# A change to a kernel

A Trainium2 kernel in Tile. Each change is traced through the code before it is run; then its result is given, and at the end why.

## The inputs

From the reference program:

~~~python
D_MODEL = 1024
BATCH = 1
SEQ = 1024
DEPTH = 1
D_MIX = D_MODEL
D_CONV = D_MIX // 2
CONV_GROUPS = 8
CONV_GROUP_DIM = D_CONV // CONV_GROUPS
CONV_WIDTH = 3
GDN_HEADS = 4
GDN_HEAD_DIM = (D_MIX - D_CONV) // GDN_HEADS
GDN_WIDTH = GDN_HEADS * GDN_HEAD_DIM
GDN_CONV_WIDTH = 4
GDN_CHUNK = 64
D_FF = 2816
NORM_EPS = 1e-6
D_IN_PROJ = 3 * D_CONV + 4 * GDN_WIDTH + 2 * GDN_HEADS
kernel_name = 'hybrid_conv_gdn_macaron'
_drawn_inputs = setup_inputs
def setup_inputs(seed: int = 0) -> dict:
    key = jax.random.key(seed)
    ks = jax.random.split(key, 20)
    nrm = lambda k_, shape, fan_in: jax.random.normal(k_, shape, jnp.float32) * (fan_in ** -0.5)
    gain = lambda k_, shape: 1.0 + 0.05 * jax.random.normal(k_, shape, jnp.float32)
    L = DEPTH
    return {
        'x': jax.random.normal(ks[0], (BATCH, SEQ, D_MODEL), jnp.float32),
        'ffn1_norm': gain(ks[1], (L, D_MODEL)),
        'ffn1_w_in': nrm(ks[2], (L, D_MODEL, 2 * D_FF), D_MODEL),
        'ffn1_w_out': nrm(ks[3], (L, D_FF, D_MODEL), D_FF),
        'mix_norm': gain(ks[4], (L, D_MODEL)),
        'w_mix_in': nrm(ks[5], (L, D_MODEL, D_IN_PROJ), D_MODEL),
        'conv_short_w': nrm(ks[6], (L, CONV_WIDTH, D_CONV), CONV_WIDTH),
        'conv_out_norm': gain(ks[7], (L, D_CONV)),
        'gdn_conv_w': nrm(ks[8], (L, GDN_CONV_WIDTH, 3 * GDN_WIDTH), GDN_CONV_WIDTH),
        'gdn_A_log': jnp.log(jax.random.uniform(ks[9], (L, GDN_HEADS), jnp.float32, 1.0, 16.0)),
        'gdn_dt_bias': 1.0 + 0.1 * jax.random.normal(ks[10], (L, GDN_HEADS), jnp.float32),
        'gdn_out_norm': gain(ks[11], (L, GDN_HEAD_DIM)),
        'w_mix_out': nrm(ks[12], (L, D_MIX, D_MODEL), D_MIX),
        'ffn2_norm': gain(ks[13], (L, D_MODEL)),
        'ffn2_w_in': nrm(ks[14], (L, D_MODEL, 2 * D_FF), D_MODEL),
        'ffn2_w_out': nrm(ks[15], (L, D_FF, D_MODEL), D_FF),
        'final_norm': gain(ks[16], (D_MODEL,)),
    }
def setup_inputs(seed=0):
    import zlib
    import numpy as np
    out = dict(_drawn_inputs(seed))
    spreads = {}
    factors = {'gdn_A_log': 3.363, 'gdn_dt_bias': 8.0, 'gdn_out_norm': 3.82, 'ffn2_norm': 3.404}
    for name, (base, spread) in spreads.items():
        noise = np.random.default_rng([zlib.crc32(name.encode()), seed]).standard_normal(out[name].shape)
        drawn = base * np.exp(spread * noise) if base else spread * noise
        out[name] = __import__('jax').numpy.asarray(drawn.astype(out[name].dtype))
    for name, factor in factors.items():
        out[name] = (out[name] * factor).astype(out[name].dtype)
    return out
~~~

## The kernel

This version passes the check below. Parts that the changes do not touch are left out, as marked.

~~~python
from contextlib import ExitStack
import concourse.bass as bass
import concourse.tile as tile
from concourse import mybir
from concourse._compat import with_exitstack
F32 = mybir.dt.float32
F32R = mybir.dt.float32r
AF = mybir.ActivationFunctionType
ALU = mybir.AluOpType
P = 128
D = 1024
T = 1024
KT = D // P
KH = KT // 2
HALF = 512
NH = T // HALF
# ... lines 17 to 19 left out
HEADS = 4
C = 128
NCH = T // C
CPH = NCH // NH
EPS = 1e-6
SLOTS = 56
RAWS = 8
WBUFS = 7
TEMPS = 16
AHEAD_PREP, AHEAD_LOAD = 4, 9
# ... lines 30 to 35 stand in the diff
C_M1 = C_IDB + BLK
C_MB = C_M1 + BLK
C_IND = C_MB + BLK * len(LEVELS)
C_PN = C_IND + 2
C_PP = C_PN + 8
NCONST = C_PP + 8
# ... lines 42 to 50 left out
def tile_hybrid(
    ctx: ExitStack,
    tc: tile.TileContext,
    xT: bass.AP,
    w1_in: bass.AP,
# ... lines 56 to 58 left out
    w_z: bass.AP,
    w_cv: bass.AP,
    w_mo: bass.AP,
    w2_in: bass.AP,
# ... lines 63 to 66 left out
):
    nc = tc.nc
    PS = bass.MemoryType.PSUM
    const = ctx.enter_context(tc.tile_pool(name="const", bufs=1))
    dram = ctx.enter_context(tc.tile_pool(name="dram", bufs=1, space=bass.MemoryType.DRAM))
    wp = ctx.enter_context(tc.tile_pool(name="wp", bufs=1))
    xp = ctx.enter_context(tc.tile_pool(name="xp", bufs=1))
    def slot(dt, name):
        return xp.tile([P, HALF], dt, name=name, tag="s", bufs=SLOTS)
    def raw_tile(name="raw"):
        return wp.tile([P, HALF], F32, name=name, tag="raw", bufs=RAWS)
    def tt_tile(name):
        return wp.tile([P, HALF], F32, name=name, tag="tt", bufs=4)
    def load(src):
        raw = raw_tile()
        tc.keep_in_program_order(nc.sync.dma_start(out=raw, in_=src))
        return raw
    def split(src, alloc, names=("hi", "lo")):
        hi = alloc(F32R, names[0])
        lo = alloc(F32R, names[1])
        tc.keep_in_program_order(nc.scalar.copy(out=hi, in_=src))
        nc.vector.tensor_tensor(out=lo, in0=src, in1=hi.bitcast(F32), op=ALU.subtract)
        return hi, lo
    def wsplit(src):
# ... lines 91 to 106 stand in the diff
        return scope["ps"].tile([P, 512], F32, name=f"ps_{tag}", tag=tag, bufs=bufs)
    def temp(dt, name):
        return temp4(dt, name)[:, 0:HALF]
    def temp4(dt, name):
        return scope["sb"].tile([P, HALF + 4], dt, name=name, tag="t", bufs=scope["temps"])
    vs = const.tile([P, NVEC], F32, name="vs")
    nc.sync.dma_start(out=vs, in_=vec)
    cs = const.tile([P, NCONST], F32, name="cs")
    early = const.tile([P, 1], F32, name="early")
    nc.vector.memset(early, 0.0)
    nc.scalar.activation(out=early, in_=early, func=AF.Square)
# ... lines 118 to 135 left out
    count, queue = [0], []
    def later(n, f):
        queue.append((count[0] + n, f))
    def tick():
        count[0] += 1
        due = [f for n, f in queue if n <= count[0]]
        queue[:] = [e for e in queue if e[0] > count[0]]
        for f in due:
            f()
# ... lines 145 to 153 left out
    class Norm:
        def __init__(self, hh, bank="ps"):
            self.hh, self.acc, self.rb, self.bank, self.waiting = hh, None, None, bank, []
        def square(self, d, eng=None):
            sq = temp(F32, "sq" if self.acc is not None else "nacc")
            nc.scalar.activation(out=sq, in_=self.hh[d], func=AF.Square)
            if self.acc is not None:
                (eng or nc.gpsimd).tensor_tensor(out=self.acc, in0=self.acc, in1=sq, op=ALU.add)
            else:
                self.acc = sq
        def reduce(self):
            cp = psum(self.bank)
            for b in range(4):
                tc.keep_in_program_order(
# ... lines 168 to 170 left out
            nc.vector.tensor_scalar(out=ms, in0=cp[:, 0:4], scalar1=1.0 / D, scalar2=EPS,
                                    op0=ALU.mult, op1=ALU.add)
            self.rs = const.tile([P, 4], F32, name="rs", tag="rs", bufs=4)
            nc.gpsimd.tensor_tensor(out=self.rs, in0=ms, in1=pneg[:, 0:4], op=ALU.pow)
        def spread(self):
            ps = psum(self.bank)
            for b in range(4):
                tc.keep_in_program_order(
                    nc.tensor.matmul(out=ps[:, b * P:(b + 1) * P], lhsT=self.rs[:, b:b + 1].broadcast_to([P, P]),
                                     rhs=ident, start=True, stop=True))
            self.rb = const.tile([P, HALF], F32, name="rb", tag="rb", bufs=2)
            nc.scalar.copy(out=self.rb, in_=ps)
            for f in self.waiting:
                f()
        def after(self, n, m):
            later(n, self.reduce)
            later(n + m, self.spread)
        def then(self, f):
            if self.rb is None:
                self.waiting.append(f)
            else:
                f()
# ... lines 193 to 199 stand in the diff
            hd_ = self.h[0][d]
            xh = slot(F32R, "xh")
            xl = slot(F32R, "xl")
            nc.scalar.activation(out=xh, in_=hd_, func=AF.Copy, scale=self.gain(d))
# ... lines 204 to 238 stand in the diff
                b["S4"][k] = split(s4, slot)
    class Pair:
        def __init__(self, x, norms, srcs, dest, done):
            self.x, self.norms, self.srcs, self.dest, self.done = x, norms, srcs, dest, done
            self.early, self.r, self.t, self.w = False, {}, {}, {}
        def get(self, *names):
            for n in names:
                row, col_ = int(n[1]) - 1, int(n[2]) - 1
                self.r[n] = load(self.srcs[col_][:, row * HALF:(row + 1) * HALF])
        def ready(self, n, src=None):
            self.w[n] = wsplit(self.r[n] if src is None else src)
        def tsum(self, n, p, q, op):
            self.t[n] = tt_tile(n)
            pool_tt(self.t[n], p, q, op)
            self.ready(n, self.t[n])
        def head1(self, first=None):
            self.early = True
            def run():
# ... lines 257 to 263 stand in the diff
                 lambda: self.ready("B21"), lambda: self.get("B21"))
        def body(self):
            r, t = self.r, self.t
            def blocks(n):
                return self.x.b[n]
            def run_p1():
                self.x_ps = psum()
                prod(self.x_ps, self.w.pop("B11"), blocks("A11"), True)
                self.p1 = temp(F32, "p1")
                nc.vector.tensor_tensor(out=self.p1, in0=self.x_ps, in1=self.norms[0].rb, op=ALU.mult)
            def prep_p6():
                t["T1"] = tt_tile("T1")
# ... lines 276 to 283 stand in the diff
                nc.vector.tensor_tensor(out=self.u2, in0=self.y, in1=self.p1, op=ALU.add)
            def run_p5():
                self.z = psum()
                prod(self.z, self.w.pop("T1"), blocks("S1"), True)
            def run_p7():
                prod(self.y, self.w.pop("T3"), blocks("S3"), False)
                u3 = temp(F32, "u3")
                nc.vector.tensor_tensor(out=u3, in0=self.y, in1=self.p1, op=ALU.add)
                nc.vector.tensor_tensor(out=self.dest("C22"), in0=self.z, in1=u3, op=ALU.add)
                self.done("C22")
            def run_p2():
                if not self.early:
                    prod(self.x_ps, self.w.pop("B21"), blocks("A12"), False)
                nc.vector.tensor_tensor(out=self.dest("C11"), in0=self.x_ps, in1=self.norms[0].rb, op=ALU.mult)
                self.done("C11")
            def run_p4():
                prod(self.y, self.w.pop("T4"), blocks("A22"), False)
                nc.vector.tensor_tensor(out=self.dest("C21"), in0=self.y, in1=self.p1, op=ALU.add)
                self.done("C21")
            def run_p3():
                prod(self.z, self.w.pop("B22"), blocks("S4"), False)
                nc.vector.tensor_tensor(out=self.dest("C12"), in0=self.z, in1=self.u2, op=ALU.add)
                self.done("C12")
            early = self.early
            if not early:
                task(run_p1, lambda: self.ready("B11"), lambda: self.get("B11"))
            task(run_p6, prep_p6, lambda: self.get(*["B11"] * early, "B12", "B22"))
            task(run_p5, lambda: self.ready("T1", t["T1"]))
            task(run_p7, lambda: self.tsum("T3", r["B22"], r["B12"], ALU.subtract))
            task(run_p2, None if early else lambda: self.ready("B21"), lambda: self.get("B21"))
            task(run_p4, lambda: self.tsum("T4", r["B21"], t["T2"], ALU.add))
            task(run_p3, lambda: self.ready("B22"))
    def gate_pair(x, norms, w_in, j, gs, store):
        t = {}
        def dest(n):
            t[n] = temp(F32, "g" + n)
            return t[n]
        def done(n):
            if n in ("C11", "C21"):
                nc.scalar.activation(out=t[n], in_=t[n], func=AF.Silu)
            other = {"C11": "C12", "C12": "C11", "C21": "C22", "C22": "C21"}[n]
            if other in t:
                hf = 0 if n in ("C11", "C12") else 1
                g = t["C12"] if hf == 0 else t["C22"]
                nc.vector.tensor_tensor(out=g, in0=g, in1=t["C21" if hf else "C11"], op=ALU.mult)
                gs[j, hf] = g
# ... lines 330 to 336 stand in the diff
            nc.sync.dma_start(out=g_dr[n][k], in_=g)
        def store(j, hf):
            k = j // 2
            if hf == 0:
                put("A11" if j % 2 == 0 else "A12", k, gs[j, 0])
            elif j % 2:
# ... lines 343 to 358 stand in the diff
        return g_dr
    def ffn_out(acc, g_dr, w_out, t1_done, t2_done):
        tsum = {}
        rows = {"B11": (0, 0), "B12": (0, 1), "B21": (1, 0), "B22": (1, 1)}
        def get(n, k):
            row, c = rows[n]
            return load(w_out[2 * k + row][:, c * HALF:(c + 1) * HALF])
        def step(banks, a, b, k, start):
            r, ops = {}, {}
            def loads():
                r["x"] = load(g_dr[a][k])
                for n in {"T1": (), "T3": (), "nT2": ("B11", "B12", "B22"), "T4": ("B21",)}.get(b, (b,)):
                    r[n] = get(n, k)
            def ready():
                if b == "nT2":
                    for n in ("T1", "nT2", "T3"):
                        tsum[n, k] = slot(F32, n)
                    pool_tt(tsum["T1", k], r["B12"], r["B11"], ALU.subtract)
                    pool_tt(tsum["nT2", k], tsum["T1", k], r["B22"], ALU.subtract)
                    pool_tt(tsum["T3", k], r["B22"], r["B12"], ALU.subtract)
                if b == "T4":
                    t = tsum[b, k] = tsum.pop(("nT2", k))
                    pool_tt(t, t, r["B21"], ALU.add)
                ops["x"] = split(r["x"], temp, ("ghi", "glo"))
                ops["w"] = wsplit(tsum[b, k] if b[0] != "B" else r[b])
            def run():
                x, w = ops["x"], ops["w"]
                if start and k == 0:
                    banks[:] = [psum() for _ in range(KH)]
                for d in range(KH):
# ... lines 389 to 391 left out
        def product(banks, a, b, start, *to, then=None, after=None):
            for k in range(NK):
                step(banks, a, b, k, start)
            def add():
# ... lines 396 to 402 left out
                if after is not None:
                    after()
            task(add)
# ... lines 406 to 408 left out
        product(ba, "nS2", "nT2", False, "C21")
        product(bb, "S4", "B22", True, "C12")
        product(ba, "S1", "T1", False, "C12", "C22", after=t1_done)
        product(bb, "S3", "T3", True, "C21", "C22", then=lambda d: t2_done(d + KH))
        product(ba, "A22", "T4", True, "C21", then=t2_done)
    def scoped(stack, name, temps=0):
        scope["sb"] = stack.enter_context(tc.tile_pool(name=name, bufs=1))
        scope["ps"] = stack.enter_context(tc.tile_pool(name=name + "ps", bufs=1, space=PS))
        scope["temps"] = temps
    def residual(src):
        tiles = [[None] * KT for _ in range(NH)]
        def fill():
            for hf in range(NH):
                for d in range(KT):
                    tiles[hf][d] = slot(F32, "h")
                    nc.sync.dma_start(out=tiles[hf][d], in_=src[hf][d])
        return tiles, fill
    h = [[slot(F32, "h") for d in range(KT)] for hf in range(NH)]
    h_dr = [[dram.tile([P, HALF], F32, name=f"h_dr{hf}{d}") for d in range(KT)] for hf in range(NH)]
    with ExitStack() as stack:
        scoped(stack, "f1", TEMPS)
        x = Blocks(h, "ffn1")
        norms = [Norm(h[hf]) for hf in range(NH)]
        firsts = []
        for d in range(KT):
            nc.sync.dma_start(out=h[0][d], in_=xT[0, d])
# ... lines 435 to 453 stand in the diff
        nm = [Norm(acc[hf]) for hf in range(NH)]
        def t1_done():
            for d in range(KT):
                xm.plain1(d)
# ... lines 458 to 466 stand in the diff
        nc.sync.dma_start(out=wba[:, 0:KT, :], in_=w_ba)
        nc.vector.tensor_tensor(out=wba[:, KT:12, :], in0=wba[:, KH:KT, :], in1=wba[:, 0:KH, :], op=ALU.subtract)
        wba2 = const.tile([P, 12, 16], F32R, name="wba2")
        nc.scalar.copy(out=wba2[:, :, 0:8], in_=wba)
        nc.vector.tensor_tensor(out=wba2[:, :, 8:16], in0=wba, in1=wba2[:, :, 0:8].bitcast(F32), op=ALU.subtract)
        ba = const.tile([P, NCH, 8], F32, name="ba")
        def project_ba(hf):
            pb = psum()
            parts = ([(0, "A11"), (KH, "A12")], [(0, "S1"), (KT, "A22")])[hf]
            steps = [(w0 + k, xm.b[n][k][i]) for w0, n in parts for k in range(KH) for i in range(2)]
            for n, (k, v) in enumerate(steps):
# ... lines 478 to 483 stand in the diff
                                    identity=ident[0:16, 0:16])
            ptv = pt[:, 0:16 * CPH].rearrange("p (c e) -> p c e", e=16)
            bl = const.tile([P, CPH, 8], F32, name="bl", tag="bl", bufs=1)
            nc.vector.tensor_copy(out=bl, in_=ptv[:, :, 8:16])
            bah = ba[:, hf * CPH:(hf + 1) * CPH, :]
            if hf == 0:
                nc.vector.tensor_tensor(out=bl, in0=ptv[:, :, 0:8], in1=bl, op=ALU.add)
# ... lines 491 to 496 stand in the diff
            return ap.rearrange("p (c e) -> p c e", e=HEADS)
        beta = small("beta")
        gcol = small("gcol")
        def gates():
            nc.scalar.activation(out=ch(beta), in_=ba[:, :, 0:4], func=AF.Exp, scale=-1.0)
            nc.vector.tensor_scalar(out=beta, in0=beta, scalar1=1.0, scalar2=None, op0=ALU.add)
            nc.vector.reciprocal(out=beta, in_=beta)
            ya = small("ya")
            nc.vector.tensor_tensor(out=ch(ya), in0=ba[:, :, 4:8],
                                    in1=vs[:, V_DT:V_DT + 4].unsqueeze(1).broadcast_to([P, NCH, HEADS]), op=ALU.add)
            ny = small("ny")
            nc.vector.tensor_scalar(out=ny, in0=ya, scalar1=-1.0, scalar2=None, op0=ALU.mult)
            nc.vector.tensor_tensor(out=ny, in0=ny, in1=ya, op=ALU.min)
            nc.scalar.activation(out=ny, in_=ny, func=AF.Exp)
            ealog = small("ealog", 4)
            nc.scalar.activation(out=ealog, in_=vs[:, V_AL:V_AL + 4], func=AF.Exp)
            ut = small("ut")
            nc.vector.tensor_scalar(out=ut, in0=ny, scalar1=2.0, scalar2=None, op0=ALU.add)
            nc.vector.reciprocal(out=ut, in_=ut)
            nc.vector.tensor_tensor(out=ut, in0=ut, in1=ny, op=ALU.mult)
            s2 = small("s2")
            nc.vector.tensor_tensor(out=s2, in0=ut, in1=ut, op=ALU.mult)
            poly = small("poly")
            nc.vector.tensor_scalar(out=poly, in0=s2, scalar1=1.0 / 15, scalar2=1.0 / 13, op0=ALU.mult, op1=ALU.add)
            for n in (11, 9, 7, 5, 3, 1):
                nc.vector.tensor_tensor(out=poly, in0=poly, in1=s2, op=ALU.mult)
                nc.vector.tensor_scalar(out=poly, in0=poly, scalar1=1.0 / n, scalar2=None, op0=ALU.add)
            nc.vector.tensor_tensor(out=poly, in0=poly, in1=ut, op=ALU.mult)
            nc.vector.tensor_scalar(out=ya, in0=ya, scalar1=0.0, scalar2=None, op0=ALU.max)
            nc.vector.scalar_tensor_tensor(out=gcol, in0=poly, scalar=2.0, in1=ya, op0=ALU.mult, op1=ALU.add)
            nc.vector.tensor_scalar(out=gcol, in0=gcol, scalar1=-1.0, scalar2=None, op0=ALU.mult)
            nc.vector.tensor_tensor(out=ch(gcol), in0=ch(gcol),
                                    in1=ealog.unsqueeze(1).broadcast_to([P, NCH, HEADS]), op=ALU.mult)
        qkv_dr = [[dram.tile([P, HEADS, HALF], F32, name=f"qkv_dr{g}{hf}") for hf in range(NH)] for g in range(3)]
        def conv4(n, hf, us):
# ... lines 532 to 534 left out
            else:
                nc.vector.tensor_copy(out=u[:, 0:3], in_=us[0][:, HALF:HALF + 3])
            acc = temp(F32, "cv")
            wc = V_GC + 4 * n
            nc.scalar.activation(out=acc, in_=u[:, 3:HALF + 3], func=AF.Copy, scale=vcol(wc + 3))
            for i in range(3):
                nc.vector.scalar_tensor_tensor(out=acc, in0=u[:, i:i + HALF], scalar=vcol(wc + i), in1=acc,
                                               op0=ALU.mult, op1=ALU.add)
            nc.scalar.activation(out=acc, in_=acc, func=AF.Silu)
            nc.sync.dma_start(out=qkv_dr[n // HEADS][hf][:, n % HEADS, :], in_=acc)
        def qkv_pair(n):
            us = {}
            def dest(name):
                us[name] = temp4(F32, "u")
                return us[name][:, 3:HALF + 3]
            def done(name):
                i = int(name[2]) - 1
                t1, t2 = (us.get(f"C{hf}{i + 1}") for hf in (1, 2))
                if name[1] == "1":
                    conv4(n + i, 0, [t1])
                    if t2 is not None:
                        conv4(n + i, 1, [t1, t2])
                elif t1 is not None:
# ... lines 558 to 577 stand in the diff
    with ExitStack() as stack:
        scoped(stack, "mx")
        mx = scope["sb"]
        rb1 = nm[0].rb
        a21 = []
        for k in range(KH):
            r = tt_tile("h21")
            nc.sync.dma_start(out=r, in_=h_dr[1][k])
            nc.vector.scalar_tensor_tensor(out=r, in0=r, scalar=xm.gain(k), in1=nm[1].rb, op0=ALU.mult, op1=ALU.mult)
            a21.append(split(r, slot))
        xs_all = [xm.b["A11"] + xm.b["A12"], a21 + xm.b["A22"]]
        ring = {n: [slot(F32R if n == "r0" else F32, n) for _ in range(b)]
# ... lines 590 to 592 left out
        def gt_tile(name, bufs=None):
# ... lines 594 to 599 left out
        def per_head(ps, lhs, rhs, start=True, stop=True):
            for t in range(HEADS):
                sl = slice(t * P, (t + 1) * P)
                nc.tensor.matmul(out=ps[:, sl], lhsT=lhs[:, sl], rhs=rhs[:, sl], start=start, stop=stop)
        def flip(src):
            ps = psum("aux")
            for t in range(HEADS):
                sl = slice(t * P, (t + 1) * P)
                nc.tensor.transpose(out=ps[:, sl], in_=src[:, sl], identity=ident)
# ... lines 609 to 628 left out
        def small_tile(name, bufs=2):
# ... lines 630 to 641 left out
        def build(c):
# ... lines 643 to 695 left out
            at = dec
# ... lines 697 to 772 left out
        def scan(c):
            hf, ts = c // CPH, slice((c % CPH) * C, (c % CPH + 1) * C)
            kg, qg, v, kd, at, y, gl, bk2, qn, qn2 = chunk.pop(c)
# ... lines 776 to 820 left out
            for t in range(HEADS):
                sl = slice(t * P, (t + 1) * P)
                nc.scalar.activation(out=ot[:, sl], in_=po[:, sl], func=AF.Copy, scale=fac[:, t:t + 1])
# ... lines 824 to 827 left out
            for pr_ in range(2):
                nc.sync.dma_start(out=y_dr[1][hf][pr_][:, :, ts], in_=heads(yt)[:, 2 * pr_:2 * pr_ + 2, :])
            yield
        def conv_norm(acc, t, hf):
            sq = mx.tile([P, HALF], F32, name="sq", tag="cs", bufs=3)
            nc.scalar.activation(out=sq, in_=acc, func=AF.Square)
            def reduce():
                pc2 = psum("mm")
# ... lines 836 to 839 left out
                nc.vector.tensor_scalar(out=ms, in0=pc2[:, 0:8], scalar1=1.0 / 64, scalar2=EPS,
                                        op0=ALU.mult, op1=ALU.add)
                rs = mx.tile([P, 8], F32, name="crs", tag="crs", bufs=2)
                nc.gpsimd.tensor_tensor(out=rs, in0=ms, in1=pneg[:, 0:8], op=ALU.pow)
                later(6, lambda: scale(rs))
            def scale(rs):
                rw = mx.tile([P, HALF], F32, name="rw", tag="cs", bufs=3)
                nc.scalar.copy(out=rw.rearrange("p (e i) -> p e i", i=64), in_=along(rs, 64))
                rb = psum("mm")
                for b in range(4):
                    nc.tensor.matmul(out=rb[:, b * P:(b + 1) * P], lhsT=rw[:, b * P:(b + 1) * P],
                                     rhs=ident, start=True, stop=True)
                nc.vector.scalar_tensor_tensor(out=acc, in0=acc, scalar=vcol(V_CO + t), in1=rb,
# ... lines 853 to 868 stand in the diff
                    wk, ks = w[k // KH], slice(k % KH * P, (k % KH + 1) * P)
                    mm3(ps, wk[0][:, ks], wk[1][:, ks], *xs_all[hf][k], k == 0, k == KT - 1)
                    if k < KT - 1:
                        yield
                evac(hf, ps)
                yield
        def z_steps():
            for t in range(HEADS):
                def evac(hf, ps):
                    s = mx.tile([P, HALF], F32, name="s", tag="cs", bufs=3)
                    if hf == 0:
                        nc.vector.tensor_tensor(out=s, in0=ps, in1=rb1, op=ALU.mult)
                    nc.scalar.activation(out=s, in_=ps if hf else s, func=AF.Silu)
                    nc.sync.dma_start(out=z_dr[hf][:, t, :], in_=s)
                yield from unit_steps(evac)
            z_done.append(True)
        def conv_steps():
            rb2 = slot(F32, "rb2")
            nc.gpsimd.tensor_tensor(out=rb2, in0=rb1, in1=rb1, op=ALU.mult)
            for t in range(4):
                ccs, us, accs = [], [], []
                def evac_c(hf, ps):
                    cc = mx.tile([P, HALF], F32, name="cc", tag="cs", bufs=3)
                    if hf == 0:
                        nc.vector.tensor_tensor(out=cc, in0=ps, in1=rb2, op=ALU.mult)
                    else:
                        nc.scalar.copy(out=cc, in_=ps)
                    ccs.append(cc)
                def evac_h(hf, ps):
                    u = mx.tile([P, HALF + 4], F32, name="u", tag="halo", bufs=2)
                    if hf == 0:
                        nc.vector.memset(u[:, 0:2], 0.0)
                    else:
                        nc.vector.tensor_copy(out=u[:, 0:2], in_=us[0][:, HALF:HALF + 2])
                    nc.vector.tensor_tensor(out=u[:, 2:HALF + 2], in0=ps, in1=ccs[hf], op=ALU.mult)
                    us.append(u)
                    wc = V_CS + 3 * t
                    acc = mx.tile([P, HALF], F32, name="acc", tag="acc", bufs=3)
                    nc.scalar.activation(out=acc, in_=u[:, 2:HALF + 2], func=AF.Copy, scale=vcol(wc + 2))
                    for i in range(2):
                        nc.vector.scalar_tensor_tensor(out=acc, in0=u[:, i:i + HALF], scalar=vcol(wc + i), in1=acc,
                                                       op0=ALU.mult, op1=ALU.add)
                    if hf == 0:
                        nc.gpsimd.tensor_tensor(out=acc, in0=acc, in1=rb1, op=ALU.mult)
                    accs.append(acc)
                def evac_b(hf, ps):
                    nc.vector.tensor_tensor(out=accs[hf], in0=ps, in1=accs[hf], op=ALU.mult)
# ... lines 916 to 922 stand in the diff
        rest = others()
        owed = [0.0]
        def pump(n):
            owed[0] += n
            while owed[0] >= 1:
                owed[0] -= 1
                next(rest, None)
        def drive(main, side, n_main, n_side):
            more = side is not None
            for n, _ in enumerate(main):
                pump(n_main)
                if more and n % 2 == 1:
                    more = next(side, 0) is None
                    pump(n_side)
            if side is not None:
                for _ in side:
                    pump(n_side)
        drive(build(0), None, *PACE[0])
        for c in range(1, NCH):
# ... lines 942 to 952 stand in the diff
        norms2 = [Norm(h2[hf]) for hf in range(NH)]
# ... lines 954 to 973 stand in the diff
                    hn = h2[hf][d]
                    nc.vector.tensor_tensor(out=hn, in0=ps, in1=hn, op=ALU.add)
                    if part == 1:
                        if hf == 0:
# ... lines 978 to 991 stand in the diff
        def scale_out(hf):
            for d in range(KT):
                a = acc[hf][d]
                if d % 2 == 0:
                    nc.scalar.activation(out=a, in_=a, func=AF.Copy, scale=vcol(V_N["final"] + d))
                    nc.gpsimd.tensor_tensor(out=a, in0=a, in1=last[hf].rb, op=ALU.mult)
                else:
                    nc.vector.scalar_tensor_tensor(out=a, in0=a, scalar=vcol(V_N["final"] + d), in1=last[hf].rb,
                                                   op0=ALU.mult, op1=ALU.mult)
                (nc.scalar if hf and d % 2 else nc.sync).dma_start(out=out[hf, d], in_=a)
        def out_t1():
            for d in range(KT):
                last[0].square(d)
            last[0].after(30, 4)
            last[0].then(lambda: scale_out(0))
        ffn_out(acc, g_dr, w2_out, out_t1, lambda d: last[1].square(d, nc.vector))
        run_tasks()
# ... lines 1009 to 1011 left out
        while queue:
            tick()
def _constants(np):
# ... lines 1015 to 1018 left out
    for b in LEVELS:
        cols.append(np.where(((e // b) % 2 == 1) & (f // b == e // b - 1), -1.0, 0.0))
    cols.append(a[:, None] // 64 == np.arange(2)[None, :])
    cols.append(np.full((P, 8), -0.5))
    cols.append(np.where(np.arange(8) < HEADS, 0.5, -0.5)[None, :] + np.zeros((P, 8)))
    return np.concatenate([np.asarray(c, np.float32) for c in cols], axis=1)
def kernel(**inputs):
# ... lines 1026 to 1032 left out
    def w_in(w):
# ... lines 1034 to 1052 left out
        "w_z": col_tiles(wm[:, 3072:3584]),
        "w_cv": col_tiles(wm[:, 0:1536]),
# ... lines 1055 to 1062 left out
    args = [nc.dram_tensor(k, v.shape, mybir.dt.from_np(v.dtype), kind="ExternalInput").ap()
# ... lines 1064 to 1070 left out
~~~

## The check

Each version is built for the chip and then run in the instruction-level simulator with its race detector on. The run must end, and the outputs must be finite and agree with the reference within bounds. A version can fail by a data race, a semaphore race, a deadlock, NaN or inf, wrong values, a read of memory that it has not written, or a refusal by the build. The simulator fills memory that was never written with NaN and refuses most reads of bytes that still belong to an earlier tile. Tile gives a tile its slot at its first write; tiles of one tag take their slots in the order in which the code first writes them, while other ready work may be reordered; a deadlock over slots is found when the kernel is built.

## Change 1, to the kernel above

~~~diff
--- before.py
+++ after.py
@@ -30,6 +30,7 @@
 BLK = 32
 NB = C // BLK
 LEVELS = (2, 4, 8, 16)
+EARLY = 4
 PACE = ((3.5, 0.0), (2.1, 0.2))
 C_ID, C_LE, C_GT, C_ONE = 0, 128, 256, 384
 C_IDB = 512
@@ -91,16 +92,23 @@
         return split(src, lambda dt, name: wp.tile([P, HALF], dt, name=name, tag=name, bufs=WBUFS), ("whi", "wlo"))
     def pool_tt(out, in0, in1, op):
         tc.keep_in_program_order(nc.gpsimd.tensor_tensor(out=out, in0=in0, in1=in1, op=op))
-    tasks = []
+    tasks, done_to = [], [0, 0, 0]
     def task(run=None, prep=None, load=None):
         tasks.append((load, prep, run))
-    def run_tasks():
-        n = len(tasks)
-        for i in range(-AHEAD_LOAD, n):
-            for stage, at in ((0, i + AHEAD_LOAD), (1, i + AHEAD_PREP), (2, i)):
-                if 0 <= at < n and tasks[at][stage] is not None:
-                    tasks[at][stage]()
-        del tasks[:]
+    def run_tasks(to=None, between=None):
+        to = len(tasks) if to is None else to
+        while done_to[2] < to:
+            for stage, ahead in ((0, AHEAD_LOAD), (1, AHEAD_PREP), (2, 0)):
+                while done_to[stage] < min(done_to[2] + ahead + (stage < 2), len(tasks)) or (
+                        stage == 2 and done_to[2] < to):
+                    f = tasks[done_to[stage]][stage]
+                    done_to[stage] += 1
+                    if f is not None:
+                        f()
+                    if stage == 2:
+                        break
+            if between is not None:
+                between()
     scope = {}
     def psum(tag="ps"):
         bufs = {"ps": 8, "mm": 4, "aux": 4}[tag]
@@ -193,7 +201,7 @@
     class Blocks:
         def __init__(self, h, which):
             self.h, self.g = h, V_N[which]
-            self.b = {}
+            self.b, self.s1 = {}, []
         def gain(self, d):
             return vcol(self.g + d)
         def plain1(self, d):
@@ -204,35 +212,42 @@
             nc.vector.scalar_tensor_tensor(out=xl, in0=hd_, scalar=self.gain(d), in1=xh.bitcast(F32),
                                            op0=ALU.mult, op1=ALU.subtract)
             self.b.setdefault("A11" if d < KH else "A12", []).append((xh, xl))
-        def normed(self, hf, d, rb):
-            hd_ = self.h[hf][d]
-            nc.vector.scalar_tensor_tensor(out=hd_, in0=hd_, scalar=self.gain(d), in1=rb,
-                                           op0=ALU.mult, op1=ALU.mult)
+        def norm1(self, rb):
+            for d in range(KT):
+                hd_ = self.h[0][d]
+                nc.vector.scalar_tensor_tensor(out=hd_, in0=hd_, scalar=self.gain(d), in1=rb,
+                                               op0=ALU.mult, op1=ALU.mult)
+        def begin2(self, k):
+            h2 = self.h[1]
+            nc.scalar.activation(out=h2[k], in_=h2[k], func=AF.Copy, scale=self.gain(k))
+            s1 = temp(F32, "s1")
+            nc.vector.scalar_tensor_tensor(out=s1, in0=h2[k + KH], scalar=self.gain(k + KH), in1=h2[k],
+                                           op0=ALU.mult, op1=ALU.add)
+            self.s1.append(s1)
         def sums(self, norms):
-            h, b = self.h, self.b
-            for d in range(KT):
-                self.normed(0, d, norms[0].rb)
+            h, b, rb = self.h, self.b, norms[1].rb
             for n in ("S1", "nS2", "S3", "S4", "A22"):
                 b[n] = [None] * KH
-            s1s, s2s = [], []
+            s2s = []
             for k in range(KH):
-                self.normed(1, k, norms[1].rb)
-                self.normed(1, k + KH, norms[1].rb)
-                s1 = temp(F32, "s1")
-                pool_tt(s1, h[1][k], h[1][k + KH], ALU.add)
+                s1 = self.s1[k]
+                nc.vector.tensor_tensor(out=s1, in0=s1, in1=rb, op=ALU.mult)
                 s2 = temp(F32, "s2")
                 nc.vector.tensor_tensor(out=s2, in0=h[0][k], in1=s1, op=ALU.subtract)
                 b["nS2"][k] = split(s2, slot)
-                s1s.append(s1)
                 s2s.append(s2)
             for k in range(KH):
-                b["S1"][k] = split(s1s[k], slot)
+                b["S1"][k] = split(self.s1[k], slot)
+                pool_tt(h[1][k], h[1][k], rb, ALU.mult)
             for k in range(KH):
                 s3 = temp(F32, "s3")
                 pool_tt(s3, h[0][k], h[1][k], ALU.subtract)
                 b["S3"][k] = split(s3, slot)
             for k in range(KH):
-                b["A22"][k] = split(h[1][k + KH], slot)
+                x22 = h[1][k + KH]
+                nc.vector.scalar_tensor_tensor(out=x22, in0=x22, scalar=self.gain(k + KH), in1=rb,
+                                               op0=ALU.mult, op1=ALU.mult)
+                b["A22"][k] = split(x22, slot)
             for k in range(KH):
                 s4 = temp(F32, "s4")
                 pool_tt(s4, h[0][k + KH], s2s[k], ALU.add)
@@ -257,7 +272,12 @@
                 self.x_ps = psum()
                 prod(self.x_ps, self.w.pop("B11"), self.x.b["A11"], True)
                 self.p1 = temp(F32, "p1")
-                nc.scalar.copy(out=self.p1, in_=self.x_ps)
+                norm = self.norms[0]
+                if norm.rb is not None:
+                    nc.vector.tensor_tensor(out=self.p1, in0=self.x_ps, in1=norm.rb, op=ALU.mult)
+                else:
+                    nc.scalar.copy(out=self.p1, in_=self.x_ps)
+                    norm.then(lambda: pool_tt(self.p1, self.p1, norm.rb, ALU.mult))
             task(run, lambda: self.ready("B11", first), None if first is not None else lambda: self.get("B11"))
         def head2(self):
             task(lambda: prod(self.x_ps, self.w.pop("B21"), self.x.b["A12"], False),
@@ -276,8 +296,6 @@
                 pool_tt(t["T1"], r["B12"], r["B11"], ALU.subtract)
                 self.tsum("T2", t["T1"], r["B22"], ALU.subtract)
             def run_p6():
-                if self.early:
-                    pool_tt(self.p1, self.p1, self.norms[0].rb, ALU.mult)
                 self.y = psum()
                 prod(self.y, self.w.pop("T2"), blocks("nS2"), True)
                 self.u2 = temp(F32, "u2")
@@ -330,7 +348,7 @@
                 store(j, hf)
         return Pair(x, norms, (w_in[j, 0], w_in[j, 1]), dest, done)
     G_BLOCKS = ("A11", "A12", "A22", "S1", "nS2", "S3", "S4")
-    def ffn_in(x, norms, w_in, n_early, firsts=None, name="f"):
+    def ffn_in(x, norms, w_in, n_early, firsts=None, name="f", also={}):
         gs = {}
         g_dr = {n: [dram.tile([P, HALF], F32, name=f"{name}{n}{k}") for k in range(NK)] for n in G_BLOCKS}
         def put(n, k, g):
@@ -343,16 +361,27 @@
                 put("A22", k, gs[j, 1])
             if j % 2 and (j, 0) in gs and (j, 1) in gs:
                 a11, a12, a21, a22 = gs[j - 1, 0], gs[j, 0], gs[j - 1, 1], gs[j, 1]
-                s = {n: temp(F32, n) for n in ("S1", "nS2", "S3", "S4")}
-                for n, (p, q, op) in {"S1": (a21, a22, ALU.add), "nS2": (a11, s["S1"], ALU.subtract),
-                                      "S3": (a11, a21, ALU.subtract), "S4": (a12, s["nS2"], ALU.add)}.items():
-                    pool_tt(s[n], p, q, op)
+                s = {}
+                def make(n, p, q, op):
+                    s[n] = temp(F32, n)
+                    pool_tt(s[n], p, q if q is not None else s[{"nS2": "S1", "S4": "nS2"}[n]],
+                            op)
                     put(n, k, s[n])
+                for i, args in enumerate((("S1", a21, a22, ALU.add), ("nS2", a11, None, ALU.subtract),
+                                          ("S3", a11, a21, ALU.subtract), ("S4", a12, None, ALU.add))):
+                    later(8 + 5 * i, lambda args=args: make(*args))
         pairs = [gate_pair(x, norms, w_in, j, gs, store) for j in range(NJ)]
+        n = 0
         for i, p in enumerate(pairs[:n_early]):
             p.head1(firsts[i] if firsts and i < len(firsts) else None)
+            if n in also:
+                task(prep=also[n])
+            n += 1
         for p in pairs[:n_early]:
             p.head2()
+            if n in also:
+                task(prep=also[n])
+            n += 1
         task(lambda: x.sums(norms))
         for p in pairs:
             p.body()
@@ -435,19 +464,25 @@
             if d % 2 == 0:
                 firsts.append(load(w1_in[d // 2, 0][:, 0:HALF]))
         nc.sync.dma_start(out=cs, in_=cst)
-        for d in range(KT):
-            nc.sync.dma_start(out=h[1][d], in_=xT[1, d])
-        for d in range(KT):
-            x.plain1(d)
-        for d in range(KT):
-            norms[0].square(d, nc.vector)
-        norms[0].after(16, 4)
-        def second():
+        def t1_rest():
             for d in range(KT):
-                norms[1].square(d, nc.vector)
-        later(20, second)
-        norms[1].after(25, 4)
-        g_dr = ffn_in(x, norms, w1_in, 4, firsts, name="f1")
+                norms[0].square(d, nc.vector)
+            norms[0].after(24, 4)
+            norms[0].then(lambda: x.norm1(norms[0].rb))
+        def t2_load():
+            for k in range(KH):
+                for d in (k, k + KH):
+                    nc.sync.dma_start(out=h[1][d], in_=xT[1, d])
+        def t2_start():
+            for k in range(KH):
+                for d in (k, k + KH):
+                    norms[1].square(d, nc.vector)
+                x.begin2(k)
+            norms[1].after(20, 4)
+        task(prep=lambda: x.plain1(0))
+        g_dr = ffn_in(x, norms, w1_in, 6, firsts, name="f1",
+                      also={0: lambda: [x.plain1(d) for d in range(1, 4)], 2: lambda: [x.plain1(d) for d in range(4, 8)],
+                            4: t1_rest, 5: t2_load, 7: t2_start})
         acc, fill = residual([[xT[hf, d] for d in range(KT)] for hf in range(NH)])
         task(fill)
         xm = Blocks(acc, "mix")
@@ -458,9 +493,12 @@
                 nm[0].square(d)
                 nc.sync.dma_start(out=h_dr[0][d], in_=acc[0][d])
             nm[0].after(30, 4)
+            nm[0].then(lambda: xm.norm1(nm[0].rb))
         def t2_done(d):
             nm[1].square(d)
             nc.sync.dma_start(out=h_dr[1][d], in_=acc[1][d])
+            if d < KH:
+                xm.begin2(d)
         ffn_out(acc, g_dr, w1_out, t1_done, t2_done)
         task(lambda: nm[1].after(6, 4))
         wba = const.tile([P, 12, 8], F32, name="wba")
@@ -478,6 +516,8 @@
                 nc.tensor.matmul(out=pb[0:16, :], lhsT=wba2[:, k, :], rhs=v, start=(n == 0), stop=(n == len(steps) - 1))
             bas = temp(F32, "bas")
             nc.scalar.copy(out=bas[0:16], in_=pb[0:16, :])
+            later(10, lambda: finish_ba(hf, bas))
+        def finish_ba(hf, bas):
             pt = psum()
             for c in range(CPH):
                 nc.tensor.transpose(out=pt[:, c * 16:(c + 1) * 16], in_=bas[0:16, c * C:(c + 1) * C],
@@ -491,6 +531,7 @@
                 nc.vector.tensor_tensor(out=bah, in0=bl, in1=along(nm[0].rs, 8), op=ALU.mult)
             else:
                 nc.vector.tensor_tensor(out=bah, in0=ptv[:, :, 0:8], in1=bl, op=ALU.add)
+                gates()
         def small(name, n=NCH * HEADS):
             return const.tile([P, n], F32, name=name, tag=name)
         def ch(ap):
@@ -558,20 +599,30 @@
                     conv4(n + i, 1, [t1, t2])
             return Pair(xm, nm, (w_qkv[n], w_qkv[n + 1]), dest, done)
         pairs = [qkv_pair(n) for n in (4, 6, 0, 2, 8, 10)]
-        for p in pairs[:3]:
+        for p in pairs[:EARLY]:
             p.head1()
-        for p in pairs[:3]:
+        for p in pairs[:EARLY]:
             p.head2()
         task(lambda: xm.sums(nm))
-        def with_ba():
-            project_ba(0)
-            project_ba(1)
-            gates()
         for i, p in enumerate(pairs):
             p.body()
-            if i == 0:
-                task(with_ba)
-        run_tasks()
+            if i == 1:
+                task(lambda: project_ba(0))
+            if i == 2:
+                task(lambda: project_ba(1))
+        order = [w_z[t] for t in range(HEADS)] + [w_cv[i * 4 + t] for t in range(4) for i in (1, 2, 0)]
+        loaded, ahead = [], []
+        def load_unit():
+            if order:
+                src = order.pop(0)
+                loaded.append([load(src[:, i * HALF:(i + 1) * HALF]) for i in range(2)])
+        def get_unit():
+            if loaded:
+                ahead.append([wsplit(r) for r in loaded.pop(0)])
+        n_qkv = len(tasks)
+        task(None, get_unit, load_unit)
+        task(None, None, load_unit)
+        run_tasks(n_qkv)
     z_dr = [dram.tile([P, HEADS, HALF], F32, name=f"z_dr{hf}") for hf in range(NH)]
     y_dr = [[[dram.tile([P, 2, HALF], F32, name=f"y_dr{part}{hf}{pr}") for pr in range(2)]
              for hf in range(NH)] for part in range(2)]
@@ -853,16 +904,11 @@
                                                op0=ALU.mult, op1=ALU.mult)
                 nc.sync.dma_start(out=y_dr[0][hf][t // 2][:, t % 2, :], in_=acc)
             later(4, reduce)
-        order = [w_z[t] for t in range(HEADS)] + [w_cv[i * 4 + t] for t in range(4) for i in (1, 2, 0)]
-        ahead, z_done = [], []
-        def get_unit():
-            src = order.pop(0)
-            raws = [load(src[:, i * HALF:(i + 1) * HALF]) for i in range(2)]
-            ahead.append([wsplit(r) for r in raws])
+        z_done = []
         def unit_steps(evac):
             w = ahead.pop(0)
-            if order:
-                get_unit()
+            load_unit()
+            get_unit()
             for hf in range(NH):
                 ps = psum("mm")
                 for k in range(KT):
@@ -916,7 +962,6 @@
                     conv_norm(accs[hf], t, hf)
                 for evac in (evac_c, evac_h, evac_b):
                     yield from unit_steps(evac)
-        get_unit()
         def others():
             yield from z_steps()
             yield from conv_steps()
@@ -942,11 +987,6 @@
             drive(build(c), scan(c - 1), *PACE[1])
         for _ in rest:
             pass
-        drive(scan(NCH - 1), None, 0, 0)
-        while queue:
-            tick()
-    with ExitStack() as stack:
-        scoped(stack, "f2", TEMPS)
         h2 = [[None] * KT for _ in range(NH)]
         h2_dr = [[dram.tile([P, HALF], F32, name=f"h2_dr{hf}{d}") for d in range(KT)] for hf in range(NH)]
         x2 = Blocks(h2, "ffn2")
@@ -954,20 +994,23 @@
         def mix_out(part, hf):
             ys, ws, w = [], [], {}
             def loads(u):
-                if u == 0:
+                if u == 0 and part == 0:
                     ys[:] = [load(y_dr[part][hf][k // 2][:, k % 2, :]) for k in range(4)]
                 w[u] = [load(w_mo[part, u][:, i * HALF:(i + 1) * HALF]) for i in range(2)]
             def ready(u):
                 if u == 0:
+                    if part == 1:
+                        ys[:] = [load(y_dr[part][hf][k // 2][:, k % 2, :]) for k in range(4)]
                     ys[:] = [split(y, slot) for y in ys]
                 w[u] = [wsplit(r) for r in w[u]]
+                if part == 0:
+                    for d in (2 * u, 2 * u + 1):
+                        h2[hf][d] = slot(F32, "h2")
+                        tc.keep_in_program_order(nc.sync.dma_start(out=h2[hf][d], in_=h_dr[hf][d]))
             def run(u):
                 for dd in range(2):
                     d = 2 * u + dd
-                    if part == 0:
-                        hn = h2[hf][d] = slot(F32, "h2")
-                        nc.sync.dma_start(out=hn, in_=h_dr[hf][d])
-                    ps = psum()
+                    ps = psum("ps" if part else "mm")
                     for k in range(4):
                         wk, sl = w[u][k // 2], slice((k % 2 * 2 + dd) * P, (k % 2 * 2 + dd + 1) * P)
                         mm3(ps, wk[0][:, sl], wk[1][:, sl], *ys[k], k == 0, k == 3)
@@ -978,14 +1021,33 @@
                             x2.plain1(d)
                         norms2[hf].square(d)
                         nc.sync.dma_start(out=h2_dr[hf][d], in_=hn)
+                        if hf == 1 and d >= KH:
+                            x2.begin2(d - KH)
             for u in range(4):
                 task(lambda u=u: run(u), lambda u=u: ready(u), lambda u=u: loads(u))
             if part == 1:
                 task(lambda: norms2[hf].after(6, 4))
-        for part in range(2):
-            for hf in range(NH):
-                mix_out(part, hf)
-        g_dr = ffn_in(x2, norms2, w2_in, 3, name="f2")
+                if hf == 0:
+                    norms2[0].then(lambda: x2.norm1(norms2[0].rb))
+        run_tasks()
+        final_scan = scan(NCH - 1)
+        for n in range(12):
+            tick()
+            if n % 4 == 3:
+                next(final_scan)
+        mix_out(0, 0)
+        mix_out(0, 1)
+        n_mix = len(tasks)
+        mix_out(1, 0)
+        mix_out(1, 1)
+        run_tasks(n_mix, lambda: next(final_scan, None))
+        for _ in final_scan:
+            pass
+        while queue:
+            tick()
+    with ExitStack() as stack:
+        scoped(stack, "f2", TEMPS)
+        g_dr = ffn_in(x2, norms2, w2_in, EARLY, name="f2")
         acc, fill = residual(h2_dr)
         task(fill)
         last = [Norm(acc[hf]) for hf in range(NH)]
~~~

### Trace

1. Hunks in order.
 - `EARLY = 4` added.
 - `run_tasks` becomes resumable: counters `done_to`, a limit `to`, and a hook `between`.
 - `Blocks`: `normed` is split into `norm1` and `begin2`; `s1` is now a temp made ahead of `sums`.
 - `head1` may scale `p1` at once or through `norm.then`; `run_p6` drops its multiply.
 - `ffn_in` gains `also`, and the S sums become `later` calls.
 - f1 setup is reordered, with six early pairs.
 - `xm.norm1` and `xm.begin2` are called as acc finishes.
 - `finish_ba` is delayed by 10 ticks; `gates` moves into it.
 - qkv: EARLY heads, `load_unit`/`get_unit` as tasks, `run_tasks(n_qkv)`.
 - `unit_steps` loads one unit further ahead.
 - `mix_out` moves into the mx scope. Its y loads for part 1 move from `loads` to `ready`, h2 loads move to `ready`, and part 0 uses PSUM tag "mm".
 - The last scan runs before and between the mix tasks.
 - f2 calls `ffn_in` with EARLY.

2. `run_tasks`, by hand. With done_to[2]=0, stage 0 runs while done_to[0] < min(0+9+1, len), so loads 0..9. Stage 1 runs while done_to[1] < 5, so preps 0..4. Stage 2: the first clause is false, the second holds, one task runs, then `break`. For general i: loads through i+9, preps through i+4, run i. That matches the old schedule in steady state. Tasks are no longer deleted and `to` is absolute; `n_mix = len(tasks)` is absolute too. The driver holds up.

3. `begin2` and `norm1` in f1. Do the reads of raw h come before the overwrite? `plain1` for d 0..7 sits in `also[0]`, `also[2]` and the first task; `t1_rest` is `also[4]`, later. `norms[0].then(x.norm1)` fires in `spread`, later still. In `t2_start`, `square` of k and k+KH is written before `begin2(k)` rescales h2[k]. Then s1 = g(k+KH)*h[k+KH] + g(k)*h[k], multiplied by rb in `sums`, equals the old sum. h[1][k] is multiplied by rb in the S1 loop before S3 reads it; A22 gets gain and rb together. The algebra holds.

4. Is `norms[1].rb` set when `sums` runs? It needs 24 ticks after the prep of `also[7]`. That task is followed by four `head2` products, and its prep runs four tasks early, so several products lie between. Where `tick` is called is in left-out lines, so this stays uncounted.

5. `make` in `ffn_in`: temps are allocated at tick 8, 13, 18, 23 after the pair. `q` for nS2 is s["S1"], made earlier; S4 takes s["nS2"]. `args=args` binds each tuple. The last pair's puts fall while early `ffn_out` products run. The printed reads of nS2, S1, S3 and S4 come k by k; the opening product lines are left out. No fault shown.

6. z/conv units. Tasks n_qkv and n_qkv+1 each carry `load_unit`; the first also carries `get_unit`. Lookahead in `run_tasks(n_qkv)` runs both loads and the prep, leaving `ahead` with one unit and `loaded` with one. `unit_steps` then pops, loads, and splits the older unit. Raws are allocated and split in the same order, unit after unit. At the end `load_unit` does nothing on an empty `order` and `get_unit` drains `loaded`. Sixteen units in, sixteen popped. The later bare `run_tasks()` completes the two empty runs.

7. `mix_out`, indices relative to the first mix task. Part 0, hf 0 is 0..3; part 0, hf 1 is 4..7; `n_mix` is 8. Part 1, hf 0 is 8..11; index 12 is the `after` task; part 1, hf 1 is 13..16; 17 is its `after`. Is y_dr[1] read before the final scan writes it? Index 8 preps at i=4 and reads y_dr[1][0], chunks 0..3, complete already. Index 13 preps at i=9, after `for _ in final_scan`. So the data order is right. Part 1 runs come after `scoped(stack, "f2", ...)`, so `psum("ps")` belongs to the f2 pool; part 0 uses "mm" in mx. Both match.

8. Now the raw ring. `raw_tile` has `bufs=RAWS`, 8 slots. Does moving the y loads keep allocation order equal to consumption order?
 - i=2: loads through index 11 have been issued. Indices 8, 9, 10, 11 each call `load` twice: 8 raws, W8a..W11b. `u == 0 and part == 0` is false at 8, so no y.
 - i=3: load 12 is None. Prep 7 splits W7.
 - i=4: load 13 issues W13a, W13b. Then prep 8 runs `ys[:] = [load(y_dr[part][hf]...) for k in range(4)]`, so Y0..Y3 come after W13b in the raw sequence.
 
 Prep 8 next runs `split(y, slot)` for the four y, and only then `wsplit(r) for r in w[u]` on W8a, W8b.

9. Can any slot come free for Y0? After W7 is split, the eight slots hold W8a..W11b, none consumed. W13a's first write needs one released. The first release possible is W8a's, which needs its read by `nc.scalar.copy(out=hi, in_=src)`. That copy is wrapped in `keep_in_program_order`, and so is the one for Y0, which comes earlier in program order on the same engine. So W8a's copy follows Y0's copy, which needs Y0's DMA. That DMA is also kept in order behind W13a's and W13b's, and tiles of one tag are first written in code order.

 The cycle: Y0 DMA → slot after W13a → release of W8a → copy of W8a → copy of Y0 → Y0 DMA.

10. Could index 13 be dropped from the cycle to save it? No: W8a..W11b alone fill all 8 slots before Y0 asks for one, and all four of those units split after Y0. Could the scheduler lift W9's copies ahead instead? They are program-ordered after Y0's as well. The old code avoided this: at u == 0 `loads` took the y raws before the W8 raws, so first-allocated was first-split, however far loads ran ahead. Part 0 still does that.

11. The same shape recurs at index 13: at i=9 loads reach 18, so W13..W16 are eight raws ahead of that half's four y raws. It is a second cycle on the same tag.

12. Remaining places, briefly. `finish_ba` reads `bas` 10 ticks later and `gates` runs only for hf 1, after hf 0 was queued first. The h2 slot loads in part 0 read h_dr, written in f1. The `pool_tt` on `p1` uses SBUF operands only, so GpSimd is legal there; the direct path reads PSUM on the Vector engine, with one PSUM input.

13. Weighing: the strongest finding is the raw slot cycle of steps 8 to 10. It depends only on printed counts (8 raws, lookaheads 9 and 4) and kept orders, so no schedule escapes it. A slot deadlock is found when the kernel is built, ahead of any value or race check. The uncounted ticks of step 4 stay a separate doubt. The expectation is that the build reports a deadlock over tag "raw".

Verdict before the run: it deadlocks (chance of passing: 4 in 100).

### Result

The version deadlocked.

~~~text
DeadlockException: Deadlock detected!
Tile raw_11506 (needed by I-11507, InstDMACopy from kernel.py::83) is waiting for a slot of tag 'raw' (without tag= or offset=, a tile's tag is its name) of pool 'wp' (bufs=8); all of that tag's slots are held by raw_11490, raw_11492, raw_11494, raw_11496, raw_11498, raw_11500, raw_11502, raw_11504.
Tile ps_mm_11710 (needed by I-11711, InstMatmult from kernel.py::154) is waiting for a slot of tag 'mm' of pool 'mxps' (bufs=4); all of that tag's slots are held by ps_mm_11614, ps_mm_11628, ps_mm_11666, ps_mm_11680.
If the tiles on a line above must be live at the same time, raise bufs= for their tag or give some of them another tag.
  line 1128, in kernel: with _tile.TileContext(nc) as tc:
~~~

## Trying a fix

In `mix_out`, ten `loads` run in a burst. With ids two apart, raw_11490 to raw_11504 are hf 1's four y, W4 and W5 of part 0; raw_11506 is W6a. Unit 4's y copy would free raw_11490, but its `slot` output must be first written after the h2 tiles of units 0 to 3. The change's `tc.keep_in_program_order` puts those h2 DMAs behind W6a's: a cycle. Thus hn never arrives, and ps_mm_11614, 11628, 11666 and 11680, runs 0 and 1, stay held against ps_mm_11710. The repair must unchain the h2 DMA. Steps 8 to 11 name another fault, hidden here: part 1's y raws follow weights split after them. Loading y earlier would precede the last scan's write, it seems, so y is given another tag; `tt` has four slots.

~~~diff
--- before.py
+++ after.py
@@ -1001,5 +1001,7 @@
                 if u == 0:
                     if part == 1:
-                        ys[:] = [load(y_dr[part][hf][k // 2][:, k % 2, :]) for k in range(4)]
+                        ys[:] = [tt_tile("y") for _ in range(4)]
+                        for k, y in enumerate(ys):
+                            nc.sync.dma_start(out=y, in_=y_dr[part][hf][k // 2][:, k % 2, :])
                     ys[:] = [split(y, slot) for y in ys]
                 w[u] = [wsplit(r) for r in w[u]]
@@ -1007,5 +1009,5 @@
                     for d in (2 * u, 2 * u + 1):
                         h2[hf][d] = slot(F32, "h2")
-                        tc.keep_in_program_order(nc.sync.dma_start(out=h2[hf][d], in_=h_dr[hf][d]))
+                        nc.sync.dma_start(out=h2[hf][d], in_=h_dr[hf][d])
             def run(u):
                 for dd in range(2):
~~~

The h2 loads no longer wait for W6a, so hf 1's y can be split and the mm banks evacuated. Part 1's raw ring then holds weights only, in the order of their splits, while y takes exactly the four `tt` slots and still loads after the scan's writes. No pool grows. The open risks are the 56 `slot` tiles, whose `ring` share is left out, and later faults in values or ticks that the build stop hid. Chance of passing: 77 in 100.

The patched version passed the check.

The pass confirms that the two edits together cure the deadlock for the check; neither was run alone, nor the patched version on a chip. Given up are the h2 loads' kept order and part 1's y in the raw ring. "The repair must unchain the h2 DMA" is too strong: a larger raw ring, or a first trip that issued loads only through index 5 before all five preps, might break the same chain, but neither was run. The old loop's six loads before prep 0 would not be enough, since load 6 would still come before prep 1 and unit 1's h2 DMAs would stay behind W6a's. "Loading y earlier would precede the last scan's write" fails for hf 0, whose chunks are complete, and for hf 1 too if the load stands in `loads`: index 13's `loads` run at i=4, while the last scan's stores are traced right after run 0.

## Why change 1 failed

Tiles of one tag are first written in code order, and on this first trip the kept h2 DMAs stay in code order behind the kept loads. A tile whose first write is kept behind a ring's loads must therefore not come, in its own tag, before tiles whose writes free that ring, where those loads wait for the slots so freed. The rule comes from Tile's slot order and the code's kept orders. The old kernel loaded h2 in `run`, unkept, so its h2 loads were not kept behind the raw ring's loads.

On a chip. The build stops while the instructions are being ordered, so no program exists and nothing reaches a chip.

The trace in hindsight. The outcome was reached by a wrong cause. Steps 8 to 10 decided it with a part 1 cycle, but ordering stopped earlier, in part 0.

Step 2 counts the ten loads of a first trip rightly, and the patched version keeps that driver and passes. What was missing is the restart at the mix tasks, which was never run by hand against the h2 DMAs kept in `ready`. Step 12 checked the h2 loads only for who wrote h_dr, not for their kept place on sync. Step 13's "strongest finding" is not the reported cycle.

The inversion of steps 8 to 11 follows from printed lines, but its deadlock is not run on its own. The patched version lacks it, since part 1's y no longer uses raw slots. Steps 4 and 5 rested on left-out lines; the patched version keeps the lines they doubted and passes, so neither hides a fault that this check finds.

To carry over. When a change keeps a load in program order behind a ring's loads, count the ring tiles issued before it on that queue, on the first trip after each restart of a lookahead driver too. Then check that none of them waits for a slot that can be freed only after that load.
